# A change to a kernel

A Trainium2 kernel in raw Bass. Each change is traced through the code before it is run; then its result is given, and at the end why.

## The inputs

From the reference program:

~~~python
D_MODEL = 1024
BATCH = 1
SEQ = 1024
DEPTH = 1
DEC_BATCH = 8
DEC_SEQ = 1
PAST_LEN = 2048
PAGE_SIZE = 128
MLA_HEADS = 8
QK_NOPE = 64
QK_ROPE = 32
QK_HEAD = QK_NOPE + QK_ROPE
V_HEAD = 64
Q_LORA = 256
KV_LORA = 256
ROPE_THETA = 10000.0
Q_BLOCK = 128
MLA_SCALE = QK_HEAD ** -0.5
C_CONV = 512
CONV_W = 31
MEM_TOKENS = 256
MEM_HEADS = 4
MEM_HD = 128
MEM_W = MEM_HEADS * MEM_HD
MEM_SCALE = MEM_HD ** -0.5
N_BRANCH = 3
IN_COLS = Q_LORA + KV_LORA + QK_ROPE + 2 * C_CONV + MEM_W + N_BRANCH * D_MODEL
N_EXPERTS = 64
TOP_K = 8
D_EXPERT = 256
D_SHARED = 256
ROUTED_SCALE = 2.5
MOE_BLOCK = 128
EPS = 1e-6
kernel_name = 'mla_conformer_memory_moe_decode_step'
~~~

The reference program's inputs, by name, type and shape:

~~~text
x_prompt: float32 [1, 1024, 1024]
x_sample: float32 [8, 1, 1024]
mem_prompt: float32 [1, 256, 1024]
cache_latent: float32 [1, 160, 128, 256]
cache_krope: float32 [1, 160, 128, 32]
state_conv: float32 [1, 8, 30, 512]
cache_mem_k: float32 [1, 8, 256, 4, 128]
cache_mem_v: float32 [1, 8, 256, 4, 128]
page_table: int32 [8, 16]
g_attn_norm: float32 [1, 1024]
w_in: float32 [1, 1024, 5152]
g_q_lora: float32 [1, 256]
w_uq: float32 [1, 256, 768]
g_q_mla: float32 [1, 96]
g_kv_lora: float32 [1, 256]
w_uk: float32 [1, 256, 8, 64]
w_uv: float32 [1, 256, 8, 64]
g_k_mla: float32 [1, 96]
w_o_mla: float32 [1, 512, 1024]
w_dw: float32 [1, 31, 512]
b_dw: float32 [1, 512]
g_conv_ln: float32 [1, 512]
b_conv_ln: float32 [1, 512]
w_conv_out: float32 [1, 512, 1024]
g_mem_norm: float32 [1, 1024]
w_mem_kv: float32 [1, 1024, 1024]
g_q_mem: float32 [1, 128]
g_k_mem: float32 [1, 128]
w_o_mem: float32 [1, 512, 1024]
w_out: float32 [1, 1024, 1024]
g_ffn_norm: float32 [1, 1024]
w_router: float32 [1, 1024, 64]
b_router: float32 [1, 64]
w_e_gate: float32 [1, 64, 1024, 256]
w_e_up: float32 [1, 64, 1024, 256]
w_e_down: float32 [1, 64, 256, 1024]
w_s_gate: float32 [1, 1024, 256]
w_s_up: float32 [1, 1024, 256]
w_s_down: float32 [1, 256, 1024]
~~~

## The kernel

This version passes the check below. Parts that the changes do not touch are left out, as marked.

~~~python
from contextlib import ExitStack
import numpy as np
import concourse.bass as bass
from concourse import mybir
F32 = mybir.dt.float32
BF16 = mybir.dt.bfloat16
I32 = mybir.dt.int32
ALU = mybir.AluOpType
ACT = mybir.ActivationFunctionType
AX = mybir.AxisListType
P = 128
D = 1024
# ... lines 13 to 15 left out
DB = 8
TOK = SEQ + DB
NHEAD, NOPE, ROPE, VH = 8, 64, 32, 64
# ... lines 19 to 22 left out
KC = CC // P
CW = 31
HIST = CW - 1
MT = 256
MH, MHD = 4, 128
MW = MH * MHD
PAST = 2048
PAGE = 128
NPAGE = PAST // PAGE
# ... lines 32 to 39 left out
SC_MEM = MHD ** -0.5
def spread(ap, n, at=1):
    v = ap.unsqueeze(at)
    shape = list(v.shape)
    shape[at] = n
    return v.broadcast_to(shape)
# ... lines 46 to 58 left out
    def sb(self, name, shape, dt=F32):
        return self.stack.enter_context(self.nc.sbuf_tensor(name, shape, dt))
# ... lines 61 to 85 left out
def stage_front(nc, a, o, keep):
    W2 = 2 * MW
    NMEM = 2
    ROWS_TILES = NMEM + NT + 1
    with Core(nc) as c:
# ... lines 91 to 106 left out
        pT = [c.ps(f"front_pT{i}", 1024) for i in range(2)]
        pK = [c.ps(f"mem_pK{t}") for t in range(NMEM)]
        pV = [c.ps(f"mem_pV{t}") for t in range(NMEM)]
        S = {n: c.sem("p_" + n) for n in """gains_in k_w_in v_w_in next_in squares mean rsq h_ready h_psum hT_ready k_psum v_psum k_out v_ready
            k_step k_mean k_rsq k_ready kT_psum kT_ready stored""".split()}
# ... lines 112 to 286 left out
def stage_tokens(nc, a, o, keep):
    SM = 16
    MEM = NHEAD
# ... lines 290 to 292 left out
    with Core(nc) as c:
# ... lines 294 to 332 left out
        pS = [c.ps(f"pS{i}") for i in range(2)]
# ... lines 334 to 337 left out
        S = {n: c.sem("t_" + n) for n in """gains_in stored proj_psum proj_free lat_mean lat_rsq c_ready
            qk_mean qk_rsq qk_ready act_psum act_free vec_psum vec_free s_psum s_free bias_ready p_ready recip scaled pv_psum o_ready
            o_stored vsteps fill_psum fill_free late_in""".split()}
# ... lines 341 to 398 left out
        with c.block() as block:
# ... lines 400 to 434 left out
            def _(act):
                taken = 0
                def fill_take(t, place):
                    nonlocal taken
                    while 2 * (taken + 1) <= halves_by[t, place]:
                        act.wait_ge(S["fill_psum"], taken + 1)
                        if taken >= 2:
                            act.wait_ge(fill_stored[taken % 2], 16 * (taken // 2))
                        act.activation(staged[taken % 2][:, :], pG[:, 0:GN], ACT.Copy).then_inc(S["fill_free"], 1)
                        taken += 1
# ... lines 445 to 464 left out
                def take_c(t):
                    r = rows_of(t)
                    for u in range(2):
                        fill_take(t - 1, f"c{u}")
                        act.wait_ge(S["act_psum"], act_after["c", t] - 1 + u)
                        act.activation(cT[:, 4 * u:4 * u + 4, 0:r], pA[:, 0:4 * r].rearrange("p (k n) -> p k n", k=4), ACT.Copy).then_inc(S["act_free"], 1)
# ... lines 471 to 474 left out
                def vk_take(t):
                    r = rows_of(t)
                    if t < NT:
                        act.wait_ge(S["proj_psum"], products["v", t])
                        act.activation(V[:, t, :], bank_of["v", t][:, :], ACT.Copy).then_inc(S["proj_free"], 1)
# ... lines 480 to 494 left out
                def exps(t, i):
# ... lines 496 to 498 left out
                    if i == MEM:
                        for m in range(MH):
                            e = act.activation(b[:, m * MT:(m + 1) * MT], b[:, m * MT:(m + 1) * MT], ACT.Exp, bias=nb[:, MEM + m:MEM + m + 1],
                                               scale=SC_MEM, accum_out=ls[:, MEM + m:MEM + m + 1])
# ... lines 503 to 506 left out
                def take_p(t, i):
                    n = order[t, i]
                    for lo, hi, on_act in parts_of(t, i):
                        if on_act:
# ... lines 511 to 513 left out
                            act.activation(PT[n % 2][:, lo:hi, :], pA[:, 0:(hi - lo) * P].rearrange("p (k n) -> p k n", n=P), ACT.Copy).then_inc(S["act_free"], 1)
                def take_o(t, w):
# ... lines 516 to 520 left out
                    act.activation(ob[:, :], pO[:, :], ACT.Copy).then_inc(S["o_ready"], 1)
                    act.wait_ge(S["o_ready"], done)
                    act.dma_start(keep.o_dram[tile, :, w, :], ob[:, :]).then_inc(S["o_stored"], 16)
                def take_q(t):
                    for u in range(2):
                        fill_take(t - 1, ("qk", "qk1")[u])
                        act.wait_ge(S["act_psum"], act_after["q", t] - 1 + u)
                        act.activation(qT[t % 2][:, 4 * u:4 * u + 4, :], pA[0:QH, :].rearrange("p (h n) -> p h n", h=4), ACT.Copy).then_inc(S["act_free"], 1)
# ... lines 529 to 559 left out
            def _(v):
# ... lines 561 to 564 left out
                def lat_norm(t):
# ... lines 566 to 572 left out
                    v.tensor_scalar(n1[0:r, 3:7], ss[0:r, 4:8], 1.0 / MHD, EPS, ALU.mult, ALU.add).then_inc(S["lat_mean"], 1)
# ... lines 574 to 580 left out
                def lat_scale(t):
# ... lines 582 to 587 left out
                    v.tensor_tensor(heads(qmn[0:r, :], MH), heads(qmn[0:r, :], MH), spread(g_qm[0:r, :], MH), ALU.mult).then_inc(S["c_ready"], 1)
# ... lines 589 to 618 left out
                def maximum(t, i):
# ... lines 620 to 624 left out
                    if i == MEM:
                        for m in range(MH):
                            v.wait_ge(S["s_psum"], first + m // 2 + 1)
# ... lines 628 to 633 left out
                        v.tensor_scalar(nb[:, MEM:MEM + MH], mx[:, MEM:MEM + MH], -SC_MEM, None, ALU.mult).then_inc(S["bias_ready"], 1)
                        return
                    parts = parts_of(t, i)
                    for u, (lo, hi, _) in enumerate(parts):
                        w = (hi - lo) * P
                        v.wait_ge(S["s_psum"], first + u + 1)
# ... lines 640 to 647 left out
                def scale(t, i):
# ... lines 649 to 652 left out
                    v.reciprocal(rl[:, at], ls[:, at]).then_inc(S["recip"], 1)
                    v.wait_ge(S["recip"], n + 1)
                    if i == MEM:
                        v.tensor_tensor(heads(b[:, :], MH), heads(b[:, :], MH), spread(rl[:, at], MT, 2), ALU.mult).then_inc(S["scaled"], 1)
# ... lines 657 to 698 left out
            def _(pe):
                filled = 0
                def fill(t, place):
                    nonlocal filled
                    while filled < halves_by[t, place]:
                        u, half = divmod(filled, 2)
                        b, g = divmod(u, 3)
                        if half == 0:
                            pe.wait_ge(fill_w_in[b % 2], 16 * (b // 2) + 16)
                            if u:
                                pe.wait_ge(S["fill_free"], u)
                        for k in range(4 * half, 4 * half + 4):
                            mm = pe.matmul(pG[:, 0:GN], ring[b % 2][:, k, :], keep.hT[:, k, g * GN:(g + 1) * GN], start=k == 0, stop=k == KD - 1)
                        if half == 1:
                            mm.then_inc(S["fill_psum"], 1)
# ... lines 714 to 762 left out
                def scores(t, i):
                    first = scores_before[t, i]
                    if i == MEM:
                        for u in range(2):
# ... lines 767 to 770 left out
                            mm.then_inc(S["s_psum"], 1)
# ... lines 772 to 775 left out
                    for u, (lo, hi, _) in enumerate(parts_of(t, i)):
                        if first + u >= 2:
                            pe.wait_ge(S["s_free"], first + u - 1)
                        pe.matmul(pS[(first + u) % 2][:, 0:(hi - lo) * P], qT[t % 2][:, i, :], kT[:, i, lo * P:hi * P], start=True, stop=True).then_inc(S["s_psum"], 1)
# ... lines 780 to 838 left out
def stage_sample(nc, a, o, keep):
    LC = LORA + 1
    NG = NPAGE // 4
    JH = NPAGE * NHEAD
    MJ = MT // P
    W = 3
    Q = 32
    GN = TOK // 3
    NFILL = 3 * len(LATE_COLUMNS)
    EARLY = 4
    with Core(nc) as c:
# ... lines 850 to 852 left out
        w_uv = c.sb("ws_uv", [P, KL, NHEAD * VH])
        g_k = c.sb("gs_k", [P, QH])
        table = c.sb("pages", [1, DB * NPAGE], I32)
        spare = keep.mergedT[:, :, :].rearrange("p k n -> p (k n)")
        lat = [spare[:, p * NPAGE * LC:(p + 1) * NPAGE * LC].rearrange("p (n l) -> p n l", l=LC) for p in range(2)]
        lat.append(c.sb("lat2", [P, NPAGE, LC])[:, :, :])
        krp = [c.sb(f"krp{p}", [P, NPAGE, ROPE]) for p in range(2)]
        mk = [c.sb(f"mk{p}", [P, MJ, MW]) for p in range(2)]
        mvs = [c.sb(f"mvs{p}", [P, MJ, MW]) for p in range(2)]
        cT = [c.sb(f"cTs{p}", [P, KL, NPAGE * P]) for p in range(2)]
# ... lines 863 to 866 left out
        q_a = c.sb("q_a", [P, KL, DB, Q])
        q_bd = c.sb("q_bd", [P, DB, 4 * NHEAD])
        q_mT = c.sb("q_mT", [P, MH, DB])
        sn = c.sb("sn", [DB, NHEAD])
        snr = c.sb("snr", [1, DB, NHEAD])
# ... lines 872 to 877 stand in the diff
        krT = [c.sb(f"krT{p}", [P, NG, P]) for p in range(2)]
        sq = [c.sb(f"sqs{p}", [P, NHEAD, NOPE]) for p in range(2)]
        ssk = [c.sb(f"ssk{p}", [P, 4, NG, NHEAD]) for p in range(2)]
        sskr = c.sb("sskr", [P, NPAGE])
        half = c.sb("half", [P, 4 * NHEAD])
        rk = [c.sb(f"rk{p}", [P, 4, NG, NHEAD]) for p in range(2)]
        sT = c.sb("sT", [P, 4, P])
        pick = c.sb("pick", [P, NG, NHEAD])
# ... lines 886 to 905 stand in the diff
        pQ, pS, pX, pR = c.ps("pQs"), c.ps("pSs"), c.ps("pXs"), c.ps("pRs")
# ... lines 907 to 913 stand in the diff
            return pK[u % 2 if u < EARLY or u == NFILL - 1 else (u + 1) % 2]
        lat_in = [[c.sem(f"s_lat_in{p}_{g}") for g in range(NG)] for p in range(W)]
        kr_in = [c.sem(f"s_kr_in{p}") for p in range(2)]
# ... lines 917 to 919 left out
        with c.block() as block:
            @block.sync
            def _(sp):
# ... lines 923 to 930 left out
                def page_of(b, n):
                    return sp.value_load(table[0:1, b * NPAGE + n:b * NPAGE + n + 1], min_val=0, max_val=NPHYS - 1)
# ... lines 933 to 936 left out
                def memory(b):
                    sp.dma_start(mk[b % 2][:, :, :], a["cache_mem_k"][0][b].rearrange("(j p) h d -> p j (h d)", p=P)).then_inc(mk_in[b % 2], 16)
                    if b >= 2:
                        sp.wait_ge(S["ctx_psum"], b - 1)
                    sp.dma_start(newb[0:1, b % 2, 0:LORA], keep.ckv[b:b + 1, :]).then_inc(new_in[b % 2], 16)
                    sp.dma_start(mvs[b % 2][:, :, :], a["cache_mem_v"][0][b].rearrange("(j p) h d -> p j (h d)", p=P)).then_inc(mv_in[b % 2], 16)
                for n in range(NPAGE):
                    latent(0, n, page_of(0, n))
                    if n == 3:
                        sp.dma_start(pick[:, :, :], a["k_pick"].rearrange("p (g h) -> p g h", g=NG)).then_inc(S["pick_in"], 16)
# ... lines 947 to 952 left out
                sp.wait_ge(S["fill_psum"], 3)
                late_weights(2)
                for b in range(1, DB):
                    if b >= W:
                        sp.wait_ge(S["ctx_psum"], b - W + 1)
# ... lines 958 to 961 left out
                    for n in range(NPAGE):
# ... lines 963 to 966 left out
                sp.wait_ge(S["fill_psum"], 6)
                late_weights(3)
                sp.wait_ge(S["fill_psum"], 9)
                sp.dma_start(keep.first_w[:, :, :], a["w_in"][0].rearrange("(k p) n -> p k n", p=P)[:, :, C_GATE:C_GATE + P]).then_inc(S["next_in"], 16)
                sp.wait_ge(S["next_in"], 16)
            @block.gpsimd
            def _(pool):
# ... lines 974 to 977 left out
                pool.memset(onesr[:, :], 1.0).then_inc(S["cleared"], 1)
# ... lines 979 to 981 left out
                pool.wait_ge(S["set_v"], 4)
                pool.dma_start(snr[0:1, :, :], sn[:, :]).then_inc(S["set_p"], 16)
                pool.wait_ge(S["cleared"], 9)
                for b in range(DB):
# ... lines 986 to 992 stand in the diff
            def _(act):
                def fill_take(u):
                    b, g = divmod(u, 3)
                    act.wait_ge(S["fill_psum"], u + 1)
                    if u >= 2:
                        act.wait_ge(fill_stored[u % 2], 16 * (u // 2))
                    act.activation(staged[u % 2][:, :], fill_bank(u)[:, 0:GN], ACT.Copy).then_inc(S["fill_free"], 1)
                    act.wait_ge(S["fill_free"], u + 1)
                    act.dma_start(keep.late_dram[b, :, g * GN:(g + 1) * GN], staged[u % 2][:, :]).then_inc(fill_stored[u % 2], 16)
                fill_take(0)
                fill_take(1)
                act.wait_ge(S["set_d"], 1)
                act.activation(w_ukT[:, :, 0:4, :].rearrange("p k h n -> p h k n"), pT[0:NOPE, :].rearrange("p (h k n) -> p h k n", h=4, k=KL), ACT.Copy).then_inc(S["set_a"], 1)
                act.wait_ge(S["set_d"], 2)
                act.activation(w_ukT[:, :, 4:8, :].rearrange("p k h n -> p h k n"), pT[0:NOPE, :].rearrange("p (h k n) -> p h k n", h=4, k=KL), ACT.Copy).then_inc(S["set_a"], 1)
                act.wait_ge(S["set_d"], 3)
                act.activation(q_gT[:, :, :], pR[0:NOPE, 0:NHEAD * DB].rearrange("p (h b) -> p h b", h=NHEAD), ACT.Copy).then_inc(S["set_a"], 1)
                act.activation(q_bd[:, :, :].rearrange("p b e -> p e b"), pS[:, 0:4 * NHEAD * DB].rearrange("p (e b) -> p e b", b=DB), ACT.Copy)
                act.activation(q_mT[:, :, :], pQ[:, 0:MH * DB].rearrange("p (h b) -> p h b", h=MH), ACT.Copy).then_inc(S["set_a"], 1)
                act.wait_ge(S["set_d"], 4)
                act.wait_ge(S["cleared"], 9)
                act.activation(q_a[:, :, :, 0:NHEAD].rearrange("p k b h -> p k h b"), pX[:, 0:KL * NHEAD * DB].rearrange("p (k h b) -> p k h b", k=KL, h=NHEAD),
                               ACT.Copy).then_inc(S["set_a"], 1)
                def take(b, g):
# ... lines 1017 to 1019 left out
                    act.activation(cT[b % 2][:, :, 4 * g * P:4 * (g + 1) * P].rearrange("p k (n q) -> p n k q", n=4), pT[:, :].rearrange("p (n k q) -> p n k q", n=4, k=KL),
                                   ACT.Copy).then_inc(S["cT_ready"], 1)
                def rope_squares(b):
                    act.wait_ge(kr_in[b % 2], 16 * NPAGE * (b // 2 + 1))
# ... lines 1024 to 1035 stand in the diff
                take(0, 0)
                for b in range(DB):
                    for n in range(NPAGE):
                        g = n // 4
                        act.wait_ge(S["kn_psum"], NPAGE * b + n + 1)
                        act.wait_ge(S["ss_ready"], max(0, NPAGE * b + n - 1))
                        act.activation(sq[n % 2][:, :, :], heads(pK[n % 2][:, :], NHEAD), ACT.Square).then_inc(S["sq_ready"], 1)
                        if n % 4 == 1 and g + 1 < NG:
                            take(b, g + 1)
                        if n == 13 and b + 1 < DB:
# ... lines 1046 to 1060 stand in the diff
                    fill_take(u)
                for r in range(2):
                    act.wait_ge(fill_stored[r], 16 * (NFILL // 2))
# ... lines 1064 to 1070 stand in the diff
                v.tensor_tensor(prod, q3, k3, ALU.mult).then_inc(S["set_v"], 1)
                v.wait_ge(S["set_v"], 2)
                for i in range(4):
                    e = v.tensor_copy(q_x[:, i, :, i * ROPE:(i + 1) * ROPE], q3[:, :, NOPE:QH])
                e.then_inc(S["set_v"], 1)
                v.tensor_reduce(sn[:, :], prod, AX.X, ALU.add).then_inc(S["set_v"], 1)
                def rope(b):
                    own = Steps(S["rot_v"], b, 3)
                    cos, sin = keep.cos[:, 0:NPAGE, :], keep.sin[:, 0:NPAGE, :]
                    v.wait_ge(kr_in[b % 2], 16 * NPAGE * (b // 2 + 1))
                    own.mark(v.tensor_tensor(kg, krp[b % 2][:, :, :], spread(g_k[:, NOPE:QH], NPAGE), ALU.mult))
# ... lines 1082 to 1087 left out
                    v.tensor_tensor(krot[:, :, 0:16], kc[:, :, 0:16], ks[:, :, 16:32], ALU.subtract)
# ... lines 1089 to 1092 left out
                    v.tensor_reduce(sskr[:, :], kr2[:, :, :], AX.X, ALU.add).then_inc(S["rot_v"], 1)
                    own.n += 1
                    own.wait(v)
                    v.tensor_scalar(sskr[:, :], sskr[:, :], 1.0 / QH, EPS, ALU.mult, ALU.add).then_inc(S["passed"], 1)
                    own.end()
                def norms(b, g):
                    v.wait_ge(S["ss_ready"], NPAGE * b + 4 * g + 4)
                    v.wait_ge(S["passed"], b + 1)
                    v.scalar_tensor_tensor(ssk[b % 2][:, :, g, :], ssk[b % 2][:, :, g, :], 1.0 / QH, spread(sskr[:, 4 * g:4 * g + 4], NHEAD, 2),
                                           ALU.mult, ALU.add).then_inc(S["n_ready"], 1)
                def scale(b):
# ... lines 1104 to 1146 stand in the diff
                        if b >= 2 and n == 0:
                            v.wait_ge(S["r_ready"], NG * (b - 1))
                        v.wait_ge(S["sq_ready"], NPAGE * b + n + 1)
                        v.tensor_reduce(ssk[b % 2][:, n % 4, n // 4, :], sq[n % 2][:, :, :], AX.X, ALU.add).then_inc(S["ss_ready"], 1)
                        if b >= 1 and n == 2:
                            scale(b - 1)
                        if n == (3 if b else 10):
                            rope(b)
                        if b >= 1:
                            if n == 4:
# ... lines 1157 to 1164 stand in the diff
                                finish(b - 1)
                        if n % 4 == 3 and (b >= 1 or n == 15):
                            norms(b, n // 4)
                        if b == 0 and 11 <= n < 14:
# ... lines 1169 to 1178 stand in the diff
            def _(pe):
                I = keep.ident
                I8 = I[0:DB, 0:DB]
                def fill(u):
# ... lines 1183 to 1185 left out
                    if u >= 2:
                        pe.wait_ge(S["fill_free"], u - (u != NFILL - 1))
                    if u == EARLY:
                        pe.wait_ge(S["sq_ready"], NPAGE * DB)
                    for k in range(KD):
                        mm = pe.matmul(fill_bank(u)[:, 0:GN], fill_w[b % 2][:, k, :], keep.hT[:, k, g * GN:(g + 1) * GN], start=k == 0, stop=k == KD - 1)
                    mm.then_inc(S["fill_psum"], 1)
# ... lines 1193 to 1195 left out
                for half_ in range(2):
                    pe.wait_ge(S["set_a"], half_)
                    for h in range(4):
                        for k in range(KL):
                            at = (h * KL + k) * P
                            hh = 4 * half_ + h
                            mm = pe.transpose(pT[0:NOPE, at:at + P], w_uk[:, k, hh * NOPE:(hh + 1) * NOPE], I[:, :])
                    mm.then_inc(S["set_d"], 1)
                pe.wait_ge(S["set_v"], 4)
                for h in range(NHEAD):
                    pe.transpose(pR[0:NOPE, h * DB:(h + 1) * DB], q_g[:, h, :], I8)
                for i in range(4):
                    for h in range(NHEAD):
                        at = (i * NHEAD + h) * DB
                        pe.transpose(pS[:, at:at + DB], q_x[:, i, h, :], I8)
                for h in range(MH):
                    mm = pe.transpose(pQ[:, h * DB:(h + 1) * DB], keep.qmn[0:DB, h * P:(h + 1) * P], I8)
                mm.then_inc(S["set_d"], 1)
                pe.wait_ge(S["set_a"], 3)
                for k in range(KL):
                    for h in range(NHEAD):
                        at = (k * NHEAD + h) * DB
                        mm = pe.matmul(pX[:, at:at + DB], w_ukT[:, k, h, :], q_gT[:, h, :], start=True, stop=True)
                mm.then_inc(S["set_d"], 1)
                def turn(b, g):
                    pe.wait_ge(lat_in[b % W][g], 64 * (b // W + 1))
                    pe.wait_ge(S["cT_ready"], NG * b + g)
                    if g == 1 and b >= 1:
                        pe.wait_ge(S["mkT_ready"], b)
                    for i in range(4):
                        for k in range(KL):
                            mm = pe.transpose(pT[:, (i * KL + k) * P:(i * KL + k + 1) * P], lat[b % W][:, 4 * g + i, k * P:(k + 1) * P], I[:, :])
                    mm.then_inc(S["cT_psum"], 1)
                def page(b, n):
                    pe.wait_ge(S["cT_ready"], NG * b + n // 4 + 1)
                    pe.wait_ge(S["sq_ready"], max(0, NPAGE * b + n - 1))
                    for k in range(KL):
                        mm = pe.matmul(pK[n % 2][:, :], cT[b % 2][:, k, n * P:(n + 1) * P], w_uk[:, k, :], start=k == 0, stop=k == KL - 1)
                    mm.then_inc(S["kn_psum"], 1)
                def turn_memory(b):
# ... lines 1236 to 1253 stand in the diff
                    mm.then_inc(S["q_psum"], 1)
                def to_keys(b):
# ... lines 1256 to 1262 stand in the diff
                        pe.wait_ge(S["pick_in"], 32)
                    by_group = pS[:, 0:JH].rearrange("p (i g h) -> p i g h", i=4, g=NG)
                    for g in range(NG):
                        pe.matmul(by_group[:, :, g, :], krT[b % 2][:, g, :], q_bd[:, b, :], start=True, stop=True)
                    for i in range(4):
# ... lines 1268 to 1289 stand in the diff
                    for i in range(4):
                        for g in range(NG):
# ... lines 1292 to 1306 stand in the diff
                fill(2)
                fill(3)
                turn(0, 0)
                for b in range(DB):
                    for n in range(NPAGE):
                        if b == 0 and n < 2:
                            pe.wait_ge(S["fill_free"], EARLY - 1 + n)
# ... lines 1314 to 1318 left out
                        if b >= 1:
                            if n == 1:
                                to_keys(b - 1)
                            if n == 4:
                                by_key(b - 1)
                            if n == 6:
# ... lines 1325 to 1330 stand in the diff
                                turn_context(b - 1)
                    turn_memory(b)
                    if b == 0:
# ... lines 1334 to 1339 left out
                fill(5)
                by_key(DB - 1)
                fill(6)
# ... lines 1343 to 1348 stand in the diff
                turn_context(DB - 1)
                fill(10)
                pe.wait_ge(S["ctxT_ready"], DB)
                pe.wait_ge(S["uv_in"], 16)
                pe.wait_ge(S["fill_free"], 10)
                for h in range(NHEAD):
                    for k in range(KL):
                        mm = pe.matmul(pK[0][0:DB, h * VH:(h + 1) * VH], ctxT[:, k, h, :], w_uv[:, k, h * VH:(h + 1) * VH], start=k == 0, stop=k == KL - 1)
                mm.then_inc(S["end_psum"], 1)
                fill(11)
                pe.wait_ge(S["end_v"], 1)
                for k in range(4):
                    mm = pe.transpose(pX[:, k * DB:(k + 1) * DB], o_s[:, k * P:(k + 1) * P], I8)
                mm.then_inc(S["end_psum"], 1)
def stage_merge(nc, a, o, keep):
# ... lines 1364 to 1366 left out
    U_C, U_B, U_END = 3 * KD, 6 * KD, 9 * KD
# ... lines 1368 to 1370 left out
    with Core(nc) as c:
# ... lines 1372 to 1393 left out
        pX = c.ps("pSums")
        pMs = pX[:, 0:2 * DB]
        S = {n: c.sem("m_" + n) for n in """small_in state_in cleared o_sample unit_psum sig_ready unit_used gated taps_psum taps_ready
            state_psum state_ready glu_sig glu tap conv_s mean_psum mean_ready centred squares var_psum sqrt_ready recip normed conv_ready
            last_psum last_ready stored state_moved""".split()}
# ... lines 1399 to 1406 left out
        with c.block() as block:
# ... lines 1408 to 1455 left out
            def _(pool):
# ... lines 1457 to 1464 left out
                pool.tensor_copy(oT[:, 1, :, SEQ:TOK], keep.moT_s[:, :, :]).then_inc(S["o_sample"], 1)
# ... lines 1466 to 1470 left out
            def _(act):
# ... lines 1472 to 1476 left out
                act.activation(taps[:, :, :], pM[:, 0:KC * (CW + 3)].rearrange("p (k n) -> p k n", k=KC), ACT.Copy).then_inc(S["taps_ready"], 1)
                for g in range(2):
                    act.wait_ge(S["state_psum"], g + 1)
                    act.activation(hist_s[:, :, 4 * g:4 * g + 4, 0:HIST],
                                   pM[:, 512:992].rearrange("p (k b r) -> p k b r", k=KC, b=4), ACT.Copy).then_inc(S["state_ready"], 1)
                gate_rows(0)
                for u in range(U_END):
# ... lines 1484 to 1493 left out
                    if U_MEAN + 1 <= u < U_MEAN + 1 + KC:
                        i = u - U_MEAN - 1
                        act.wait_ge(S["centred"], i + 1)
                        act.activation(convT[:, i, :], y[:, i, :], ACT.Square).then_inc(S["squares"], 1)
                    if u == U_VAR:
                        act.wait_ge(S["var_psum"], 1)
                        act.activation(mean[:, 0:SEQ], pM[:, :], ACT.Sqrt, scale=1.0 / CC, bias=eps[:, :])
                        act.activation(mean[:, SEQ:TOK], pMs[:, DB:2 * DB], ACT.Sqrt, scale=1.0 / CC, bias=eps[:, :]).then_inc(S["sqrt_ready"], 1)
                    for i in range(KC if u == U_VAR + 4 + KC else 0):
                        act.wait_ge(S["normed"], i + 1)
                        act.activation(convT[:, i, :], y[:, i, :], ACT.Silu, scale=g_ln[:, i:i + 1], bias=b_ln[:, i:i + 1]).then_inc(S["conv_ready"], 1)
            @block.vector
            def _(v):
                v.sem_inc(S["unit_used"], 3)
                v.wait_ge(S["cleared"], 3)
                def conv(first, to):
                    for n in range(first, min(to, NTAP)):
# ... lines 1511 to 1522 left out
                        if j == CW - 1:
                            v.tensor_tensor(prod_s[:, :, :], hist_s[:, i, :, :], spread(taps[:, i, 0:CW], DB), ALU.mult).then_inc(S["conv_s"], 1)
                            v.wait_ge(S["conv_s"], 3 * i + 1)
                            v.tensor_reduce(y[:, i, SEQ:TOK], prod_s[:, :, :], AX.X, ALU.add).then_inc(S["conv_s"], 1)
# ... lines 1527 to 1549 left out
                for u in range(U_END):
# ... lines 1551 to 1553 left out
                    step = (3 if u < KC - 1 else 5 - (u % 5 == 0)) if u < U_C else 4
# ... lines 1555 to 1565 left out
                    if U_MEAN <= u < U_MEAN + KC:
                        i = u - U_MEAN
                        v.tensor_tensor(y[:, i, :], y[:, i, :], mean[:, :], ALU.add).then_inc(S["centred"], 1)
                    if U_VAR + 1 <= u < U_VAR + 4:
                        i = u - U_VAR - 1
                        v.wait_ge(S["sqrt_ready"], 1)
                        v.reciprocal(mean[:, i * GN:(i + 1) * GN], mean[:, i * GN:(i + 1) * GN]).then_inc(S["recip"], 1)
# ... lines 1573 to 1660 left out
def stage_mixer(nc, a, keep):
    NTT = NT + 1
    GN = TOK // 3
    with Core(nc) as c:
# ... lines 1665 to 1670 left out
        before = c.sb("before", [P, P])
# ... lines 1672 to 1707 left out
        pX = [c.ps(f"pXf{p}", 1024) for p in range(2)]
        pT = c.ps("pTf", 1024)
        pR, pC = c.ps("pRf"), c.ps("pCf")
# ... lines 1711 to 1713 left out
        S = {n: c.sem("f_" + n) for n in """router_in shared_in small_in set_p trash_in x2_psum x2_ready squares
            mean rsq h2_ready hT_psum hT_ready route_psum sc_ready steps mask_ready rank_psum tab_ready
            unit_psum silu_ready unit_used count table_filled rec_ready rec_stored rec_done order_ready ranked sd_in""".split()}
# ... lines 1717 to 2071 left out
        S = {n: c.sem("e_" + n) for n in """table_in tables_in rows_ready gi_ready si_ready g_psum u_psum silu_ready h_ready xT_ready y_psum y_act y_vec
            rows_added passed pass_added copied cleared sh_psum sh_added""".split()}
# ... lines 2074 to 2112 left out
                    sp.sem_inc(S["passed"], 1)
# ... lines 2114 to 2119 left out
                    sp.sem_inc(S["passed"], 1)
# ... lines 2121 to 2126 left out
                sp.sem_inc(S["passed"], 1)
                sp.wait_ge(added[1], n * (16 * TAILS) + 16)
                sp.sem_inc(S["passed"], 1)
# ... lines 2130 to 2143 left out
                    pool.sem_inc(S["passed"], 1)
# ... lines 2145 to 2153 left out
                        pool.sem_inc(S["passed"], 1)
# ... lines 2155 to 2161 left out
                    pool.sem_inc(S["passed"], 1)
# ... lines 2163 to 2168 left out
                        pool.sem_inc(S["passed"], 1)
# ... lines 2170 to 2207 left out
                        act.sem_inc(S["passed"], 1)
# ... lines 2209 to 2211 left out
                        act.sem_inc(S["passed"], 1)
# ... lines 2213 to 2260 left out
                    v.sem_inc(S["passed"], 1)
# ... lines 2262 to 2275 left out
                        v.sem_inc(S["passed"], 1)
# ... lines 2277 to 2281 left out
                    v.sem_inc(S["passed"], 1)
# ... lines 2283 to 2302 left out
                    v.sem_inc(S["passed"], 1)
# ... lines 2304 to 2353 left out
                    pe.sem_inc(S["passed"], 1)
# ... lines 2355 to 2358 left out
    keep = Keep()
    keep.o_dram = nc.dram_tensor("attention_out", [NT, P, 2, 4 * P], F32, kind="Internal").ap()
    keep.fill_dram = nc.dram_tensor("raw_columns", [len(FILL_COLUMNS), P, TOK], F32, kind="Internal").ap()
    keep.late_dram = nc.dram_tensor("raw_columns_late", [len(LATE_COLUMNS), P, TOK], F32, kind="Internal").ap()
    keep.h_dram = nc.dram_tensor("tokens_normed", [ROWS, D], F32, kind="Internal").ap()
    keep.acc_dram = nc.dram_tensor("sums", [PASSES * ROWS, D], F32, kind="Internal").ap()
    keep.table = nc.dram_tensor("slot_records", [GR * NE * GT, 2], F32, kind="Internal").ap()
    with Core(nc) as top:
        keep.ident = top.sb("ident", [P, P])
        keep.mhalf = top.sb("minus_half", [P, 16])
        keep.mergedT = top.sb("mergedT", [P, KD, TOK])
# ... lines 2370 to 2373 left out
            keep.moT_s = mid.sb("moT_s", [P, MH, DB])
# ... lines 2375 to 2385 left out
                    keep.mkT = front.sb("mkT", [P, MH, MT])
# ... lines 2387 to 2396 left out
        keep.passes = top.sb("passes", [1, 1], I32)
        keep.order = top.sb("expert_order", [1, NE], I32)
        keep.shT = top.sb("shared_hT", [P, 2, TOK])
        keep.x2 = top.sb("x2", [P, NT, D])
        keep.x2_s = top.sb("x2_sample", [DB, D])
        keep.w_sd = top.sb("w_sd", [P, 2, D])
        stage_mixer(nc, a, keep)
        stage_experts(nc, a, o, keep)
def constants():
# ... lines 2406 to 2411 left out
    made = dict(
# ... lines 2413 to 2416 left out
        pick=np.where(np.arange(32)[None] == (row // 32 * NHEAD + row % 32)[:, None], np.where(row % 32 < NHEAD, 1.0, 0.0)[:, None], 0.0),
        unite=np.where(np.arange(NHEAD)[None] == (row % 32)[:, None], 1.0, 0.0),
        before=np.triu(np.ones((P, P)), 1),
# ... lines 2420 to 2454 left out
~~~

## The check

Each version is built for the chip and then run in the instruction-level simulator with its race detector on. The run must end, and the outputs must be finite and agree with the reference within bounds. A version can fail by a data race, a semaphore race, a deadlock, NaN or inf, wrong values, a read of memory that it has not written, or a refusal by the build. The simulator fills memory that was never written with NaN and refuses most reads of bytes that still belong to an earlier tile.

## Change 1, to the kernel above

~~~diff
--- before.py
+++ after.py
@@ -872,6 +872,7 @@
         kgc = c.sb("kgc", [P, 2, NPAGE, ROPE])
         kg, kc = kgc[:, 0, :, :], kgc[:, 1, :, :]
         prod = heads(kgc[0:DB, :, :, :].rearrange("p w n r -> p (w n r)")[:, 0:NHEAD * QH], NHEAD)
+        o_s = kgc[0:DB, :, :, :].rearrange("p w n r -> p (w n r)")[:, 0:NHEAD * VH]
         ks = c.sb("ks", [P, NPAGE, ROPE])
         kr2 = c.sb("kr2", [P, NPAGE, ROPE])
         krot = c.sb("krot", [P, NPAGE, ROPE])
@@ -886,20 +887,21 @@
         unite = c.sb("unite", [P, NHEAD])
         s = c.sb("s_keys", [P, JH])
         pr = c.sb("p_keys", [P, NPAGE, Q])
-        m1 = c.sb("m1", [P, 2])
-        m2 = c.sb("m2", [1, 2, NHEAD])
-        mb = c.sb("mb", [P, 2, NHEAD])
+        m1 = c.sb("m1", [P, 1])
+        m2 = c.sb("m2", [1, NHEAD])
+        mb = c.sb("mb", [P, NHEAD])
         newb = c.sb("new_b", [1, 2, LC])
         pn0 = c.sb("p_new0", [1, NHEAD])
         pn = c.sb("p_new", [1, Q])
-        mkT = c.sb("mkTs", [P, MJ * MH, P])
-        ms = c.sb("ms", [P, MJ, MH])
+        mkT = c.sb("mkTs", [P, MH, MT])
+        m_col = c.sb("m_col", [P, 4])
+        m_max, m_bias, m_den, m_rden = (m_col[:, i:i + 1] for i in range(4))
+        m_row = c.sb("m_row", [P, MT])
         mp = c.sb("mps", [P, MJ, MH])
-        rsum = c.sb("rsum", [P, MH])
+        m_ctx = c.sb("m_ctx", [P, MHD])
         rden = c.sb("rden", [P, NHEAD])
         ctx = c.sb("ctx", [P, LC])
         ctxT = c.sb("ctxT", [P, KL, NHEAD, DB])
-        o_s = c.sb("o_s", [DB, NHEAD * VH])
         onesr = c.sb("onesr", [P, P])
         pT = c.ps("pTs", 1024)
         pK = [c.ps("pKs0"), c.ps("pKs1")]
@@ -907,7 +909,7 @@
         S = {n: c.sem("s_" + n) for n in """w_in uv_in table_in pick_in set_v set_a set_p set_d cleared zeroed kr_sq rot_v rot_ready krT_psum krT_ready
             cT_psum cT_ready kn_psum sq_ready ss_ready q_psum sT_ready s_psum n_ready r_ready s_ready sT_psum m1_ready m1T_psum m2_ready
             mb_psum centred p_ready ctx_psum den ctx_ready ctxT_psum ctxT_ready mkT_psum mkT_ready ms_psum
-            ms_ready mo_ready end_psum end_v passed fill_psum fill_free next_in""".split()}
+            ms_ready mo_ready mm_ready me_ready mn_ready mT_psum mp_ready mc_ready end_psum end_v passed fill_psum fill_free next_in""".split()}
         fill_in = [c.sem(f"s_fill_in{r}") for r in range(2)]
         fill_stored = [c.sem(f"s_fill_stored{r}") for r in range(2)]
         def fill_bank(u):
@@ -986,7 +988,7 @@
                     for g in range(NG):
                         pool.wait_ge(S["n_ready"], NG * b + g + 1)
                         if g == 0 and b >= 2:
-                            pool.wait_ge(S["s_ready"], 4 * b - 4)
+                            pool.wait_ge(S["s_ready"], 3 * b - 3)
                         pool.tensor_tensor(rk[b % 2][:, :, g, :], ssk[b % 2][:, :, g, :], half[:, :].rearrange("p (j h) -> p j h", h=NHEAD), ALU.pow).then_inc(S["r_ready"], 1)
                 pool.wait_ge(S["set_p"], 16)
             @block.scalar
@@ -1024,12 +1026,16 @@
                     if b >= 1:
                         act.wait_ge(S["rot_v"], 3 * b)
                     act.activation(kr2[:, :, :], krp[b % 2][:, :, :], ACT.Square).then_inc(S["kr_sq"], 1)
+                def memory_exp(b):
+                    act.wait_ge(S["mm_ready"], 2 * b + 2)
+                    if b >= 1:
+                        act.wait_ge(S["mT_psum"], b)
+                    act.activation(m_row[:, :], pS[:, MT:2 * MT], ACT.Exp, scale=SC_MEM, bias=m_bias, accum_out=m_den).then_inc(S["me_ready"], 1)
                 def exps(b):
                     act.wait_ge(S["centred"], b + 1)
                     if b >= 1:
                         act.wait_ge(S["ctx_psum"], b)
                     act.activation(pr[:, :, 0:NHEAD], s[:, :].rearrange("p (j h) -> p j h", h=NHEAD), ACT.Exp, scale=SC_MLA)
-                    act.activation(mp[:, :, :], ms[:, :, :], ACT.Exp, scale=SC_MEM)
                     act.activation(pn[0:1, 0:NHEAD], pn0[:, :], ACT.Exp, scale=SC_MLA).then_inc(S["p_ready"], 1)
                 fill_take(2)
                 fill_take(3)
@@ -1046,15 +1052,19 @@
                             take(b + 1, 0)
                         if n == (2 if b else 9):
                             rope_squares(b)
+                        if n == 4 and b >= 1:
+                            memory_exp(b - 1)
                         if n == 8 and b >= 1:
                             exps(b - 1)
                     act.wait_ge(S["mkT_psum"], b + 1)
-                    act.activation(mkT[:, :, :], pT[:, :].rearrange("p (n q) -> p n q", q=P), ACT.Copy).then_inc(S["mkT_ready"], 1)
+                    act.activation(mkT[:, :, :], pT[:, :].rearrange("p (h n) -> p h n", h=MH), ACT.Copy).then_inc(S["mkT_ready"], 1)
                     act.wait_ge(S["krT_psum"], b + 1)
                     act.activation(krT[b % 2][:, :, :], pR[:, :].rearrange("p (g q) -> p g q", g=NG), ACT.Copy).then_inc(S["krT_ready"], 1)
                     act.wait_ge(S["q_psum"], b + 1)
                     act.activation(sT[:, :, :], pQ[:, :].rearrange("p (n q) -> p n q", q=P), ACT.Copy).then_inc(S["sT_ready"], 1)
-                for u in range(EARLY, EARLY + 4):
+                fill_take(EARLY)
+                memory_exp(DB - 1)
+                for u in range(EARLY + 1, EARLY + 4):
                     fill_take(u)
                 exps(DB - 1)
                 for u in range(EARLY + 4, NFILL):
@@ -1064,7 +1074,7 @@
             @block.vector
             def _(v):
                 v.memset(q_x, 0.0)
-                v.memset(m2[:, :, :], 0.0).then_inc(S["set_v"], 1)
+                v.memset(m2[:, :], 0.0).then_inc(S["set_v"], 1)
                 v.wait_ge(S["w_in"], 32)
                 q3, k3 = heads(keep.qn[0:DB, :], NHEAD), heads(keep.kn[0:DB, :], NHEAD)
                 v.tensor_tensor(q_g[:, :, :], q3[:, :, 0:NOPE], spread(g_k[0:DB, 0:NOPE], NHEAD), ALU.mult)
@@ -1104,43 +1114,52 @@
                     v.wait_ge(S["ms_psum"], b + 1)
                     if b >= 1:
                         v.wait_ge(S["p_ready"], b)
-                    v.tensor_copy(ms[:, :, :], pX[:, 0:MJ * MH].rearrange("p (j h) -> p j h", j=MJ)).then_inc(S["s_ready"], 1)
+                        v.wait_ge(S["me_ready"], b)
+                    v.tensor_reduce(m_max, pS[:, MT:2 * MT], AX.X, ALU.max).then_inc(S["mm_ready"], 1)
+                    v.wait_ge(S["mm_ready"], 2 * b + 1)
+                    v.tensor_scalar(m_bias, m_max, -SC_MEM, None, ALU.mult).then_inc(S["mm_ready"], 1)
                     v.wait_ge(S["r_ready"], NG * b + NG)
                     v.wait_ge(S["s_psum"], b + 1)
                     v.tensor_copy(s[:, :], pS[:, 0:JH]).then_inc(S["s_ready"], 1)
-                    v.wait_ge(S["s_ready"], 4 * b + 2)
+                    v.wait_ge(S["s_ready"], 3 * b + 1)
                     v.tensor_tensor(s[:, :], s[:, :], pX[:, 64:64 + JH], ALU.add).then_inc(S["s_ready"], 1)
-                    v.wait_ge(S["s_ready"], 4 * b + 3)
+                    v.wait_ge(S["s_ready"], 3 * b + 2)
                     v.tensor_tensor(s[:, :], s[:, :], rk[b % 2][:, :, :, :].rearrange("p i g h -> p (i g h)"), ALU.mult).then_inc(S["s_ready"], 1)
                 def maxima(b):
                     v.wait_ge(S["sT_psum"], b + 1)
-                    v.tensor_reduce(m1[:, 0:1], pR[:, 0:P], AX.X, ALU.max)
-                    v.tensor_reduce(m1[0:MJ * MH, 1:2], pR[0:MJ * MH, P:2 * P], AX.X, ALU.max).then_inc(S["m1_ready"], 1)
+                    v.tensor_reduce(m1[:, :], pR[:, 0:P], AX.X, ALU.max).then_inc(S["m1_ready"], 1)
                 def maximum(b):
                     v.wait_ge(S["m1T_psum"], b + 1)
-                    v.tensor_reduce(m2[0:1, 1, :], pX[0:1, 64:64 + JH].rearrange("p (j h) -> p h j", h=NHEAD), AX.X, ALU.max)
-                    v.tensor_reduce(m2[0:1, 0, 0:MH], pX[0:1, 192:192 + MJ * MH].rearrange("p (j h) -> p h j", h=MH), AX.X, ALU.max).then_inc(S["ms_ready"], 1)
+                    v.tensor_reduce(m2[0:1, :], pX[0:1, 64:64 + JH].rearrange("p (j h) -> p h j", h=NHEAD), AX.X, ALU.max).then_inc(S["ms_ready"], 1)
                     v.wait_ge(S["ms_ready"], 2 * b + 1)
-                    v.tensor_tensor(m2[0:1, 1, :], m2[0:1, 1, :], snr[0:1, b, :], ALU.max).then_inc(S["m2_ready"], 1)
+                    v.tensor_tensor(m2[0:1, :], m2[0:1, :], snr[0:1, b, :], ALU.max).then_inc(S["m2_ready"], 1)
+                def memory_share(b):
+                    v.wait_ge(S["me_ready"], b + 1)
+                    v.reciprocal(m_rden, m_den).then_inc(S["mn_ready"], 1)
+                    v.wait_ge(S["mn_ready"], 2 * b + 1)
+                    v.tensor_scalar(m_row[:, :], m_row[:, :], m_rden, None, ALU.mult).then_inc(S["mn_ready"], 1)
+                def memory_keys(b):
+                    v.wait_ge(S["mT_psum"], b + 1)
+                    if b >= 1:
+                        v.wait_ge(S["ctx_psum"], b)
+                    v.tensor_copy(mp[:, :, :], pR[:, MT:2 * MT].rearrange("p (j h i) -> p j h i", j=MJ, h=MH)[:, :, :, 0]).then_inc(S["mp_ready"], 1)
                 def centre(b):
                     v.wait_ge(S["mb_psum"], b + 1)
-                    v.tensor_copy(mb[:, :, :], pX[:, 256:272].rearrange("p (w h) -> p w h", w=2)).then_inc(S["ms_ready"], 1)
+                    v.tensor_copy(mb[:, :], pX[:, 264:272]).then_inc(S["ms_ready"], 1)
                     v.wait_ge(S["ms_ready"], 2 * b + 2)
-                    v.tensor_tensor(s[:, :].rearrange("p (j h) -> p j h", h=NHEAD), s[:, :].rearrange("p (j h) -> p j h", h=NHEAD), spread(mb[:, 1, :], NPAGE), ALU.subtract)
-                    v.tensor_tensor(ms[:, :, :], ms[:, :, :], spread(mb[:, 0, 0:MH], MJ), ALU.subtract)
-                    v.tensor_tensor(pn0[:, :], snr[0:1, b, :], mb[0:1, 1, :], ALU.subtract).then_inc(S["centred"], 1)
+                    v.tensor_tensor(s[:, :].rearrange("p (j h) -> p j h", h=NHEAD), s[:, :].rearrange("p (j h) -> p j h", h=NHEAD), spread(mb[:, :], NPAGE), ALU.subtract)
+                    v.tensor_tensor(pn0[:, :], snr[0:1, b, :], mb[0:1, :], ALU.subtract).then_inc(S["centred"], 1)
                 def context(b):
                     v.wait_ge(S["ctx_psum"], b + 1)
-                    v.reciprocal(rsum[:, :], pX[:, 320:320 + MH]).then_inc(S["den"], 1)
                     if b >= 1:
                         v.wait_ge(S["ctxT_psum"], b)
                     v.tensor_copy(ctx[:, :], pX[:, 0:LC]).then_inc(S["ctx_ready"], 1)
-                    v.wait_ge(S["den"], 2 * b + 1)
-                    v.tensor_tensor(keep.moT_s[:, :, b], pX[:, 328:328 + MH], rsum[:, :], ALU.mult).then_inc(S["mo_ready"], 1)
+                    v.tensor_copy(m_ctx[:, :], pQ[:, 0:MHD]).then_inc(S["mc_ready"], 1)
                 def finish(b):
                     v.wait_ge(S["ctxT_psum"], b + 1)
                     v.reciprocal(rden[:, :], pX[:, 384:384 + NHEAD]).then_inc(S["den"], 1)
-                    v.wait_ge(S["den"], 2 * b + 2)
+                    v.tensor_copy(keep.moT_s[:, :, b], pX[:, 328:328 + MH]).then_inc(S["mo_ready"], 1)
+                    v.wait_ge(S["den"], b + 1)
                     v.tensor_tensor(ctxT[:, :, :, b], pX[:, 352:368].rearrange("p (k h) -> p k h", k=KL), spread(rden[:, :], KL), ALU.mult).then_inc(S["ctxT_ready"], 1)
                 for b in range(DB):
                     for n in range(NPAGE):
@@ -1157,8 +1176,10 @@
                                 maxima(b - 1)
                             if n == 6:
                                 maximum(b - 1)
+                                memory_share(b - 1)
                             if n == 8:
                                 centre(b - 1)
+                                memory_keys(b - 1)
                             if n == 12:
                                 context(b - 1)
                             if n == 14:
@@ -1169,10 +1190,10 @@
                             norms(b, n - 11)
                     if b == 0:
                         v.wait_ge(S["set_p"], 16)
-                for step in (scale, maxima, maximum, centre, context, finish):
+                for step in (scale, maxima, maximum, memory_share, centre, memory_keys, context, finish):
                     step(DB - 1)
                 v.wait_ge(S["end_psum"], 1)
-                v.tensor_copy(o_s[:, :], pK[0][0:DB, :]).then_inc(S["end_v"], 1)
+                v.tensor_copy(o_s, pK[0][0:DB, :]).then_inc(S["end_v"], 1)
                 v.wait_ge(S["end_psum"], 2)
                 v.tensor_copy(keep.oT_s[:, :, :], pX[:, 0:4 * DB].rearrange("p (k b) -> p k b", k=4)).then_inc(S["end_v"], 1)
             @block.tensor
@@ -1236,18 +1257,20 @@
                     pe.wait_ge(mk_in[b % 2], 16 * (b // 2 + 1))
                     pe.wait_ge(S["cT_ready"], min(NG * b + NG + 1, NG * DB))
                     for n in range(MJ * MH):
-                        mm = pe.transpose(pT[:, n * P:(n + 1) * P], mk[b % 2][:, n // MH, (n % MH) * P:(n % MH + 1) * P], I[:, :])
+                        mm = pe.transpose(pT[:, n * P:(n + 1) * P], mk[b % 2][:, n % MJ, (n // MJ) * P:(n // MJ + 1) * P], I[:, :])
                     mm.then_inc(S["mkT_psum"], 1)
                 def turn_rope(b):
                     pe.wait_ge(S["rot_ready"], b + 1)
                     if b >= 1:
                         pe.wait_ge(S["m1_ready"], b)
+                        pe.wait_ge(S["mp_ready"], b)
                     for g in range(NG):
                         mm = pe.transpose(pR[:, g * P:(g + 1) * P], krot[:, 4 * g:4 * g + 4, :].rearrange("p n r -> p (n r)"), I[:, :])
                     mm.then_inc(S["krT_psum"], 1)
                 def scores(b):
                     if b >= 1:
                         pe.wait_ge(S["sT_ready"], b)
+                        pe.wait_ge(S["mc_ready"], b)
                     for k in range(KL):
                         for g in range(NG):
                             mm = pe.matmul(pQ[Q * g:Q * g + Q, :], q_a[:, k, b, :], cT[b % 2][:, k, g * 512:(g + 1) * 512], start=k == 0, stop=k == KL - 1)
@@ -1256,7 +1279,7 @@
                     pe.wait_ge(S["krT_ready"], b + 1)
                     pe.wait_ge(S["sT_ready"], b + 1)
                     if b >= 1:
-                        pe.wait_ge(S["s_ready"], 4 * b)
+                        pe.wait_ge(S["s_ready"], 3 * b)
                         pe.wait_ge(S["ctxT_ready"], b)
                         pe.wait_ge(S["mo_ready"], b)
                     else:
@@ -1268,22 +1291,27 @@
                         mm = pe.matmul(pX[:, 64 + i * 32:64 + (i + 1) * 32], sT[:, i, :], pick[:, :, :].rearrange("p g h -> p (g h)"), start=True, stop=True)
                     mm.then_inc(S["s_psum"], 1)
                     pe.wait_ge(S["mkT_ready"], b + 1)
-                    for n in range(MJ * MH):
-                        mm = pe.matmul(pX[:, n:n + 1], mkT[:, n, :], q_mT[:, n % MH, b:b + 1], start=True, stop=True)
+                    if b >= 1:
+                        pe.wait_ge(S["me_ready"], b)
+                    for h in range(MH):
+                        mm = pe.matmul(pS[Q * h:Q * h + Q, MT:2 * MT], q_mT[:, h, b:b + 1].broadcast_to([P, Q]), mkT[:, h, :], start=True, stop=True)
                     mm.then_inc(S["ms_psum"], 1)
                 def by_key(b):
-                    pe.wait_ge(S["s_ready"], 4 * b + 4)
+                    pe.wait_ge(S["s_ready"], 3 * b + 3)
                     if b + 1 < DB:
                         pe.wait_ge(S["krT_ready"], b + 1)
-                    pe.transpose(pR[:, 0:P], s[:, :], I[:, :])
-                    pe.transpose(pR[0:MJ * MH, P:2 * P], ms[:, :, :].rearrange("p j h -> p (j h)"), I[:, :]).then_inc(S["sT_psum"], 1)
+                    pe.transpose(pR[:, 0:P], s[:, :], I[:, :]).then_inc(S["sT_psum"], 1)
                 def by_head(b):
                     pe.wait_ge(S["m1_ready"], b + 1)
-                    pe.transpose(pX[0:1, 64:64 + JH], m1[:, 0:1], I[:, :])
-                    pe.transpose(pX[0:1, 192:192 + MJ * MH], m1[0:MJ * MH, 1:2], I[0:MJ * MH, 0:MJ * MH]).then_inc(S["m1T_psum"], 1)
+                    pe.transpose(pX[0:1, 64:64 + JH], m1[:, :], I[:, :]).then_inc(S["m1T_psum"], 1)
                 def share_maximum(b):
                     pe.wait_ge(S["m2_ready"], b + 1)
-                    pe.matmul(pX[:, 256:272], onesr[0:1, :], m2[0:1, :, :].rearrange("p w h -> p (w h)"), start=True, stop=True).then_inc(S["mb_psum"], 1)
+                    pe.matmul(pX[:, 264:272], onesr[0:1, :], m2[0:1, :], start=True, stop=True).then_inc(S["mb_psum"], 1)
+                def turn_share(b):
+                    pe.wait_ge(S["mn_ready"], 2 * b + 2)
+                    for n in range(MJ):
+                        mm = pe.transpose(pR[:, MT + n * P:MT + (n + 1) * P], m_row[:, n * P:(n + 1) * P], I[:, :])
+                    mm.then_inc(S["mT_psum"], 1)
                 def contexts(b):
                     pe.wait_ge(S["p_ready"], b + 1)
                     pe.wait_ge(mv_in[b % 2], 16 * (b // 2 + 1))
@@ -1292,15 +1320,16 @@
                             pe.matmul(pX[Q * g:Q * g + Q, 0:LC], pr[:, i * NG + g, :], lat[b % W][:, 4 * g + i, :], start=i == 0, stop=i == 3 and g > 0)
                     pe.wait_ge(new_in[b % 2], 16 * (b // 2 + 1))
                     pe.matmul(pX[0:Q, 0:LC], pn[0:1, :], newb[:, b % 2, :], start=False, stop=True)
+                    pe.wait_ge(S["mp_ready"], b + 1)
+                    pe.wait_ge(S["sT_ready"], b + 1)
                     for n in range(MJ):
-                        pe.matmul(pX[:, 320:320 + MH], onesr[:, :], mp[:, n, :], start=n == 0, stop=n == MJ - 1)
-                    for h in range(MH):
-                        for n in range(MJ):
-                            mm = pe.matmul(pX[:, 328 + h:329 + h], mvs[b % 2][:, n, h * P:(h + 1) * P], mp[:, n, h:h + 1], start=n == 0, stop=n == MJ - 1)
+                        for h in range(MH):
+                            mm = pe.matmul(pQ[Q * h:Q * h + Q, 0:MHD], mp[:, n, h:h + 1].broadcast_to([P, Q]), mvs[b % 2][:, n, h * P:(h + 1) * P], start=n == 0, stop=n == MJ - 1)
                     mm.then_inc(S["ctx_psum"], 1)
                 def turn_context(b):
                     pe.wait_ge(S["ctx_ready"], b + 1)
-                    pe.wait_ge(S["mo_ready"], b + 1)
+                    pe.wait_ge(S["mc_ready"], b + 1)
+                    pe.matmul(pX[:, 328:328 + MH], m_ctx[:, :], pick[:, :, 0], start=True, stop=True)
                     for k in range(KL):
                         pe.matmul(pX[:, 352 + k * NHEAD:352 + (k + 1) * NHEAD], ctx[:, k * P:(k + 1) * P], unite[:, :], start=True, stop=True)
                     pe.matmul(pX[:, 384:384 + NHEAD], ctx[:, LORA:LC].broadcast_to([P, P]), unite[:, :], start=True, stop=True).then_inc(S["ctxT_psum"], 1)
@@ -1325,6 +1354,7 @@
                                 by_head(b - 1)
                             if n == 7:
                                 share_maximum(b - 1)
+                                turn_share(b - 1)
                             if n == 10:
                                 contexts(b - 1)
                             if n == 13:
@@ -1343,6 +1373,7 @@
                 by_head(DB - 1)
                 fill(7)
                 share_maximum(DB - 1)
+                turn_share(DB - 1)
                 fill(8)
                 contexts(DB - 1)
                 fill(9)
~~~

### Trace

1. The diff, in order.
- `o_s` becomes a view of `kgc`.
- `m1`, `m2`, `mb` lose their memory column; `mkT` is [P, MH, MT]; `m_col`, `m_row`, `m_ctx` are new; `ms`, `rsum` go.
- Six semaphores: `mm_ready`, `me_ready`, `mn_ready`, `mT_psum`, `mp_ready`, `mc_ready`.
- Pool: the `s_ready` threshold becomes 3b-3.
- Scalar: `memory_exp` reads `pS[:, 256:512]`; `exps` drops the memory line; the tail is reordered.
- Vector: `scale`, `maxima`, `maximum`, `centre`, `context`, `finish` change; `memory_share`, `memory_keys` are new.
- Tensor: memory scores go to `pS`, transposed shares to `pR[:, 256:512]`, memory context to `pQ[:, 0:128]`, its turned form to `pX[:, 328:332]`; `turn_share` is new.

2. Space and `o_s`. New bytes per partition are 16 + 1024 + 512; removed are 2048 for `o_s`, 32 for `ms`, 16 for `rsum`, and parts of `m1`, `m2`, `mb`. The total shrinks. `o_s` takes 512 of the 1024 floats. It is written after `end_psum` 1, long after the printed uses of `kgc` by `prod` and `rope(7)`, whose results fed `end_psum`. The lines 1082-1087 are left out.

3. Memory scores, h = 2: the stationary operand is `q_mT[:, 2, b:b+1]` broadcast to 32 columns, the output partitions 64:96, columns 256:512. Each row of the quadrant holds head 2's 256 scores. `turn_memory` writes n = 5 from `mk[:, 1, 256:384]` (j = 1, h = 2) to columns 640:768, and `(h n)` puts that at h = 2, keys 128:256. Consistent. Each matmul is its own group, so clearing bits in the bank loses nothing.

4. `m_col`, `m_row`. At b = 0 the vector engine raises `mm_ready` to 1 (max) and 2 (bias), with a wait at 1 between. Scalar waits for 2, writes `m_row` and `m_den`. `memory_share` waits `me_ready` 1, writes `m_rden`, waits `mn_ready` 1, scales, giving 2. At b = 3 the exp waits `mm_ready` 8 and `mT_psum` 3, which follows `mn_ready` 6, so `m_row` and `m_den` are free; `scale(3)` waits `me_ready` 3 before touching `m_max`. At b = 7 the values are 16, 7 and `mn_ready` 14. Every first read has a writer.

5. `s_ready` now gains three per batch: copy, add, multiply. Waits are 3b+1, 3b+2, and `by_key` 3b+3. Pool at b = 2 waits 3, the end of `scale(0)`, which read `rk[0]`; at b = 7 it waits 18, the end of `scale(5)`. `to_keys(7)` waits 21. `ms_ready` stays at two per batch; `den` is one per batch and `finish` waits b+1.

6. `pR`. `turn_share(b)` writes 256:512 after `mn_ready` 2b+2; `by_head(b)` earlier on the tensor queue waited `m1_ready` b+1, so `maxima` has finished with the bank. `krT_ready` b+1 was awaited in `to_keys(b)`, closing the scalar copy. `turn_rope(b)` now waits `mp_ready` b, closing the vector read. `memory_keys` picks columns j*128 + 32h, the transposes of row 32h; `mp` is guarded by `ctx_psum` b.

7. `pQ`. `contexts(b)` waits `sT_ready` b+1 before overwriting columns 0:128. The n loop is outside the h loop; do the four groups clear one another's bits? The Trainium skill's PSUM page says on trn2 a first matmul clears bits per bank and 32-partition quadrant; each h has its own quadrant, so n = 1 adds onto its own n = 0. `scores(b)` waits `mc_ready` b before reusing the bank, and `turn_context` waits `mc_ready` b+1.

8. `turn_context`: `pick[:, :, 0]` has a one at row 32g for column g, since column 8g equals `row // 32 * 8 + row % 32` only there. The result is `out[d, h] = m_ctx[32h, d]`, as `moT_s` wants. `m_ctx` is normalised because `m_row` was. `pick` was awaited through `pick_in` 32. `finish` reads `pX` after `ctxT_psum`; the next `to_keys` waits `mo_ready` and `ctxT_ready`. `m_ctx` is rewritten only after `ctxT_psum` b.

9. Deadlock, middle trip b = 3: tensor issues `to_keys(2)` at n 1; vector runs `scale(2)` at n 2 after publishing `ss_ready` 51; scalar at n 4 needs only 51 before its square, then `memory_exp(2)`. Vector's n 6 share feeds tensor's n 7 transposes, vector's n 8 `memory_keys`, then `contexts` at n 10. All point forward. Tail: `fill(7)` needs `fill_free` 6, so unit 5, taken after `memory_exp(7)`, whose scores `to_keys(7)` must supply; `by_key(7)` after `fill(5)` fits that order, though lines 1334 to 1339 are left out. `exps(7)` follows unit 7; `centre(7)` needs the share after `fill(7)`; `fill(8)` needs 7 and `contexts(7)` the exps. No cycle.

10. `pS` is one bank used by three engines. Tensor writes for b+1 follow `ctxT_ready` b+1, hence after the exp and the copy; `scale` waits `ms_psum` before any read, so no read meets a write. Scalar reads 256:512 after `mm_ready` 2b+2, and vector then reads 0:128 with `v.tensor_copy(s[:, :], pS[:, 0:JH])`. Does anything order these two reads? Scalar's `ss_ready` wait reaches only the reduction before `scale`. Nothing orders them; in the tail both may start at once. The PSUM page says two engines reading one bank and quadrant collide on the chip. The columns are disjoint and neither access writes, so no bytes depend on the order. Whether the simulator's detector counts such a read pair is not shown by the code.

11. Weighing: shapes, counts, values and slot reuse close. The one open place is the read pair of step 10: as a conventional race it needs a write, as a bank collision it would be reported as a race. Every pair that includes a write is ordered, the reads of `pS` by `v.wait_ge(S["ms_psum"], b + 1)` and tensor's next writes by `pe.wait_ge(S["ctxT_ready"], b)`. The forecast is a narrow pass, with a PSUM bank conflict on `pS` as the alternative.

Verdict before the run: it passes the check (chance of passing: 58 in 100).

### Result

The version failed with a data race.

~~~text
PsumBankConflict: PSUM bank conflict (core 0): DVE READ(pSs) and the earlier Activation READ(pSs) both use PSUM bank 5, partitions 0-31, and nothing orders them: the earlier instruction is Activation instruction #482 and engine DVE is only synchronized with Activation instructions through #478.
Prior Instruction I-8201 : ACT Activation wait:S[s_mm_ready]>=2 out=[dt.float32@m_row_set:[[256, 128], [1, 256]], dt.float32@m_col_set+2:[[4, 128], [1, 1]]] in=[dt.float32@pSs_set+256:[[512, 128], [1, 256]], dt.float32@m_col_set+1:[[4, 128], [1, 1]], 0.08838834764831845, 0] func=ActivationFunctionType.Exp  update:S[s_me_ready]++1
Current Instruction I-8835 : DVE TensorCopy wait:S[s_s_psum]>=1 out=[dt.float32@s_keys_set:[[128, 128], [1, 128]]] in=[dt.float32@pSs_set:[[512, 128], [1, 128]]]  update:S[s_s_ready]++1
~~~

## Trying a fix

Step 10 found it: Activation #482, the `memory_exp(0)` read of `pSs` from column 256, carries `s_mm_ready>=2`; the DVE copy of columns 0 to 127 waits `s_s_psum>=1` and is synchronized only through Activation #478. Copying before `mm_ready` is raised orders every batch.

~~~diff
--- before.py
+++ after.py
@@ -1116,10 +1116,10 @@
                         v.wait_ge(S["p_ready"], b)
                         v.wait_ge(S["me_ready"], b)
+                    v.wait_ge(S["s_psum"], b + 1)
+                    v.tensor_copy(s[:, :], pS[:, 0:JH]).then_inc(S["s_ready"], 1)
                     v.tensor_reduce(m_max, pS[:, MT:2 * MT], AX.X, ALU.max).then_inc(S["mm_ready"], 1)
                     v.wait_ge(S["mm_ready"], 2 * b + 1)
                     v.tensor_scalar(m_bias, m_max, -SC_MEM, None, ALU.mult).then_inc(S["mm_ready"], 1)
                     v.wait_ge(S["r_ready"], NG * b + NG)
-                    v.wait_ge(S["s_psum"], b + 1)
-                    v.tensor_copy(s[:, :], pS[:, 0:JH]).then_inc(S["s_ready"], 1)
                     v.wait_ge(S["s_ready"], 3 * b + 1)
                     v.tensor_tensor(s[:, :], s[:, :], pX[:, 64:64 + JH], ALU.add).then_inc(S["s_ready"], 1)
~~~

Both vector reads of `pS` now precede the bias whose `mm_ready` 2b+2 releases the exp, and the next copy still follows `me_ready` b. The copy stays behind `ms_psum`, so no tensor write meets it. `s_ready` still gains three per batch in the same order, and no wait or space is added. The remaining risk is a second fault behind the first, in `pR`, `pQ` or the left-out lines. Chance of passing: 84 in 100.

The patched version passed the check.

The run confirms that the reordered `scale` closes the reported pair and that nothing further fails the check; the patched version was not run on a chip. It cures the fault without a new wait or count. It gives up the overlap in which the Exp could run beside the copy of `pS[:, 0:JH]`; the new layout stays whole, and the printed lines show no second place to mend.

## Why change 1 failed

The rule that decides the case comes from the PSUM page of the Trainium skill: two engines on one bank and quadrant conflict, reads against reads and disjoint columns included. Before the change the memory scores lay in `pX`, and after the setup no printed scalar line read `pS`, so the copy in `scale` had no scalar read to meet.

On a chip the page measured that overlapping ScalarE and VectorE reads raise `PSUM_COLLISION` and mostly return wrong data.

The trace in hindsight. Step 10 found the exact pair and said "Nothing orders them", then went wrong with "so no bytes depend on the order": the PSUM page measured that colliding reads mostly return wrong data. It left the verdict open with "Whether the simulator's detector counts such a read pair is not shown by the code", and step 11 leaned to a pass with "as a conventional race it needs a write". Step 10 took disjoint columns and the absence of a write as grounds for doubt, and step 11 the absence of a write, though the page just cited counts such a pair as a collision.

Step 11's claim that "Every pair that includes a write is ordered" stands for `pS` on the printed waits, and the patched version keeps it so. Step 1 said that `m1`, `m2` and `mb` lose their memory column; for `m2` and `mb` it was a row of eight values. Step 8 gave a false reason for `pick[:, :, 0]`, that column 8g equals `row // 32 * 8 + row % 32` only at row 32g: row 8 also gives 8. The inner `np.where(row % 32 < NHEAD, 1.0, 0.0)` puts a zero there, so the step's result holds. The recounted thresholds 3b+3, 2b+2 and `ss_ready` 51 at b = 3 hold.

To carry over. When a change gives a second engine a read of a PSUM bank, list every access of that bank by the first engine after the increment that releases the second. Two reads by different engines in one bank and quadrant that nothing orders are a conflict, whatever the columns.
